# A change to a kernel

A Trainium2 kernel in Tile. Each change is traced through the code before it is run; then its result is given, and at the end why.

## The inputs

From the reference program:

~~~python
D_MODEL = 1024
BATCH = 1
SEQ = 256
DEPTH = 2
N_A = (DEPTH + 1) // 2
N_B = DEPTH // 2
HEAD_DIM = 64
A_GROUPS = 3
A_HEADS_PER_GROUP = 5
A_HEADS = A_GROUPS * A_HEADS_PER_GROUP
A_WIDTH = A_HEADS * HEAD_DIM
DILATED_PATTERNS = ((128, 1), (512, 4), (2048, 16))
QUERY_BLOCK = 128
ROT_DIM = HEAD_DIM // 4
ROPE_THETA = 500000.0
NEG_INF = -1e30
CHUNK = 128
GMLP_HALF = 2 * D_MODEL
GMLP_GROUPS = 8
N_EXPERT_GROUPS = 4
EXPERTS_PER_GROUP = 4
N_EXPERTS = N_EXPERT_GROUPS * EXPERTS_PER_GROUP
TOP_K_INNER = 2
D_EXPERT = 256
EPS = 1e-6
kernel_name = "hybrid_dilated_attn_gmlp_hmoe_encoder"
_drawn_inputs = setup_inputs
def setup_inputs(seed: int = 0) -> dict:
    key = jax.random.key(seed)
    ks = jax.random.split(key, 24)
    f32 = jnp.float32
    def nrm(k, shape, fan_in, s=1.0):
        return jax.random.normal(k, shape, f32) * (s * fan_in ** -0.5)
    def gain(k, shape):
        return 1.0 + 0.02 * jax.random.normal(k, shape, f32)
    D = D_MODEL
    return {
        "x": jax.random.normal(ks[0], (BATCH, SEQ, D), f32),
        "c": jax.random.normal(ks[1], (BATCH, D), f32),
        "norm_mix": gain(ks[2], (DEPTH, D)),
        "norm_ffn": gain(ks[3], (DEPTH, D)),
        "w_ada": nrm(ks[4], (DEPTH, D, 6 * D), D, 0.5),
        "b_ada": 0.01 * jax.random.normal(ks[5], (DEPTH, 6 * D), f32),
        "a_w_qkv": nrm(ks[6], (N_A, D, 3 * A_WIDTH), D),
        "a_w_o": nrm(ks[7], (N_A, A_WIDTH, D), A_WIDTH),
        "b_w_in": nrm(ks[8], (N_B, D, 2 * GMLP_HALF), D),
        "b_v_gain": gain(ks[9], (N_B, GMLP_HALF)),
        "b_w_s": nrm(ks[10], (N_B, GMLP_GROUPS, CHUNK, CHUNK), CHUNK),
        "b_b_s": 1.0 + 0.01 * jax.random.normal(ks[11], (N_B, GMLP_GROUPS, CHUNK), f32),
        "b_w_o": nrm(ks[12], (N_B, GMLP_HALF, D), GMLP_HALF),
        "r_w_group": nrm(ks[13], (DEPTH, D, N_EXPERT_GROUPS), D),
        "r_b_group": 0.01 * jax.random.normal(ks[14], (DEPTH, N_EXPERT_GROUPS), f32),
        "r_w_expert": nrm(ks[15], (DEPTH, N_EXPERT_GROUPS, D, EXPERTS_PER_GROUP), D),
        "r_b_expert": 0.01 * jax.random.normal(ks[16], (DEPTH, N_EXPERT_GROUPS, EXPERTS_PER_GROUP), f32),
        "e_w_gate": nrm(ks[17], (DEPTH, N_EXPERTS, D, D_EXPERT), D),
        "e_w_up": nrm(ks[18], (DEPTH, N_EXPERTS, D, D_EXPERT), D),
        "e_w_down": nrm(ks[19], (DEPTH, N_EXPERTS, D_EXPERT, D), D_EXPERT),
        "final_norm": gain(ks[20], (D,)),
    }
def setup_inputs(seed=0):
    import zlib
    import numpy as np
    out = dict(_drawn_inputs(seed))
    spreads = {}
    factors = {'norm_mix': 4.728,
     'norm_ffn': 3.771,
     'b_ada': 2.864,
     'b_v_gain': 8.0,
     'b_b_s': 8.0,
     'r_b_group': 5.013,
     'r_b_expert': 8.0,
     'final_norm': 2.951}
    for name, (base, spread) in spreads.items():
        noise = np.random.default_rng([zlib.crc32(name.encode()), seed]).standard_normal(out[name].shape)
        drawn = base * np.exp(spread * noise) if base else spread * noise
        out[name] = __import__('jax').numpy.asarray(drawn.astype(out[name].dtype))
    for name, factor in factors.items():
        out[name] = (out[name] * factor).astype(out[name].dtype)
    return out
~~~

## The kernel

This version passes the check below. Parts that the changes do not touch are left out, as marked.

~~~python
from contextlib import ExitStack
import concourse.bass as bass
import concourse.tile as tile
from concourse import mybir
from concourse._compat import with_exitstack
F32 = mybir.dt.float32
F32R = mybir.dt.float32r
BF16 = mybir.dt.bfloat16
I32 = mybir.dt.int32
U32 = mybir.dt.uint32
AF = mybir.ActivationFunctionType
OP = mybir.AluOpType
AX = mybir.AxisListType
PSUM = bass.MemoryType.PSUM
P = 128
D = 1024
T = 256
DC = D // P
NB = T // P
NH = 15
HD = 64
NE = 16
CAP = 64
# ... lines 24 to 29 stand in the diff
def encoder(ctx: ExitStack, tc: tile.TileContext, a: dict, out: bass.AP, dbg=None):
# ... lines 31 to 42 stand in the diff
        return t
    def bank(name, shape=(P, 512)):
        return ps.tile(list(shape), F32, name=name, tag="b", bufs=4)
    def bank2(name, shape=(P, 1024)):
        return ps.tile(list(shape), F32, name=name, tag="s", bufs=2)
    mm = nc.tensor.matmul
    V, S, G = nc.vector, nc.scalar, nc.gpsimd
    def rows(src, n):
        return bass.AP(tensor=src.tensor, offset=src.offset, ap=[[0, P], [1, n]])
    X = [const.tile([P, D], F32, name=f"X{b}") for b in range(NB)]
    cact = const.tile([P, D], F32, name="cact")
    for b in range(NB):
        nc.sync.dma_start(X[b], a["x"][b * P:(b + 1) * P, :])
    nc.scalar.dma_start(cact, rows(a["c"], D))
    cst = const.tile([P, C_N], F32, name="cst")
    nc.scalar.dma_start(cst, a["cst"])
    cols = const.tile([P, K_N], F32, name="cols")
    nc.scalar.dma_start(cols, a["cols"])
    wr = const.tile([P, 2, DC, 32], F32, name="wr")
# ... lines 62 to 64 left out
    ident = cst[:, C_ID:C_ID + P]
    iota = cst[:, C_IOTA:C_IOTA + CAP]
    iota4 = cst[:, C_I4:C_I4 + 4]
    junk = const.tile([P, D], BF16, name="junk")
    nhalf = const.tile([P, 1], F32, name="nhalf")
# ... lines 70 to 74 left out
    zeros = const.tile([P, 512], BF16, name="zeros")
# ... lines 76 to 95 left out
    def gains(l, f, j0, j1):
# ... lines 97 to 102 left out
        for j in [slice(j0, j1)]:
# ... lines 104 to 106 left out
            V.tensor_tensor(b[:, j], modc[l][:, o(sh)], cols[:, o(kb + sh)], op=OP.add)
    def row_gate(l, f):
        c0 = 40 if f else 16
        col = sm.tile([P, DC], F32, name="gcol")
        V.tensor_tensor(col, modc[l][:, c0:c0 + 8], cols[:, K_B + 48 * l + c0:K_B + 48 * l + c0 + 8], op=OP.add)
        g = const.tile([P, D], F32, name=f"gt{l}{f}", tag="gt", bufs=2)
        for h in range(2):
            p = bank("pgt", (P, 4, P))
            for j in range(4):
                nc.tensor.transpose(p[:, j, :], col[:, 4 * h + j:4 * h + j + 1].to_broadcast([P, P]), ident)
            S.activation(g[:, h * 512:(h + 1) * 512], p.rearrange("p a b -> p (a b)"), AF.Copy)
        gt[l, f] = g
    def ada(n):
        for _ in range(n):
            if ada_next[0] >= 48:
                return
            l, i = divmod(ada_next[0], 24)
            ada_next[0] += 1
            w = load("wada", a["w_ada"][l, i])
            for h, c in enumerate(ada_cols(l, i)):
                V.scalar_tensor_tensor(junk, w[:, h * D:(h + 1) * D], 1.0, cact, op0=OP.mult, op1=OP.mult,
# ... lines 128 to 147 stand in the diff
            p = bank("ptr", (P, 4, P))
# ... lines 149 to 250 stand in the diff
            for g in range(3):
                i = 3 * h + g
# ... lines 253 to 269 stand in the diff
                PT[h] = big("PT", (P, 6, T))
            e = prob.pop(s)
            for u in range(2):
                p = bank("pP", (P, 3, P))
# ... lines 274 to 284 stand in the diff
                c = i // 2
                if i % 2 == 0:
                    pav[c] = bank("pav", (P, T))
                r = slice((i % 2) * HD, (i % 2) * HD + HD)
                for kb in range(NB):
                    mm(pav[c][r, :], VV[:, kb, i * HD:(i + 1) * HD], PT[h][:, 2 * POS[g] + kb, :],
# ... lines 291 to 433 stand in the diff
        xlo = big("xlo", (P, NB, D), F32R)
        hT = big("hT", (P, DC, T))
        for b in range(NB):
            r = rstd_of(X[b], b)
            V.tensor_scalar_mul(xnf[:, b, :], X[b], r)
            def evac(b, h, p):
                for j in range(4):
                    k = 4 * h + j
                    o = hT[:, k, b * P:(b + 1) * P]
                    if j % 2:
                        S.activation(o, p[:, j, :], AF.Identity, bias=bb[:, k:k + 1], scale=g[:, k:k + 1])
                    else:
                        V.tensor_scalar(o, p[:, j, :], g[:, k:k + 1], bb[:, k:k + 1], op0=OP.mult, op1=OP.add)
            transpose_rows(xnf[:, b, :], b, evac)
        for b in range(NB):
            S.activation(xhi[:, b, :], xnf[:, b, :], AF.Copy)
            G.tensor_tensor(xlo[:, b, :], xnf[:, b, :], xhi[:, b, :].bitcast(F32), op=OP.subtract)
        pl = bank("pl", (P, T))
        for k in range(DC):
# ... lines 453 to 459 stand in the diff
            nc.tensor.transpose(pt[:, b, :], lt[:, b * P:(b + 1) * P], ident)
        L = sm.tile([P, NB, 32], F32, name="L", bufs=1)
        V.tensor_reduce(L, pt.rearrange("p b (t c) -> p b c t", t=4), axis=AX.X, op=OP.add)
        rbl = rb[:, None, 20 * l:20 * l + 20].to_broadcast([P, NB, 20])
        V.tensor_tensor(LG[:, :, 0:4], L[:, :, 0:4], rbl[:, :, 0:4], op=OP.add)
        V.tensor_tensor(L[:, :, 4:20], L[:, :, 4:20], rbl[:, :, 4:20], op=OP.add)
        m8 = sm.tile([P, 2, NB, 8], F32, name="m8", bufs=1)
        i8 = sm.tile([P, 2, NB, 8], U32, name="i8", bufs=1)
        for b in range(NB):
            V.max(m8[:, 0, b, :], LG[:, b, :])
        for b in range(NB):
            V.max_index(i8[:, 0, b, :], m8[:, 0, b, :], LG[:, b, :])
        fi = sm.tile([P, 3, NB], F32, name="fi", bufs=1)
        V.tensor_copy(fi[:, 0, :], i8[:, 0, :, 0])
        ohg = sm.tile([P, NB, 4], F32, name="ohg", bufs=1)
        i4 = iota4[:, None, :].to_broadcast([P, NB, 4])
        V.tensor_tensor(ohg, i4, fi[:, 0, :, None].to_broadcast([P, NB, 4]), op=OP.is_equal)
        tmp = sm.tile([P, NB, 4, 4], F32, name="tmp", bufs=1)
        for b in range(NB):
            V.tensor_tensor(tmp[:, b], L[:, b, 4:20].rearrange("p (g e) -> p e g", e=4),
                            ohg[:, b, None, :].to_broadcast([P, 4, 4]), op=OP.mult)
# ... lines 481 to 501 left out
        V.tensor_tensor(rk, pr, af, op=OP.mult)
# ... lines 503 to 540 left out
        V.scalar_tensor_tensor(nx, mc[:, 0, :], 3 * CAP + 0.5, mc[:, 1, :], op0=OP.is_gt, op1=OP.add)
        self_ = sel.rearrange("p b e c -> p b (e c)")
        sgf = sg.rearrange("p b e c -> p b (e c)")
        xeT, wts, pgu = {}, {}, {}
        def gather(q, part=None):
            if not part:
                xeT[q] = big("xeT", (P, DC, T))
            for h in range(4) if part is None else (2 * part, 2 * part + 1):
                p = bank("pg", (P, 2, T))
                for u in range(2):
                    d = 2 * h + u
                    for b in range(NB):
                        for xi, x_ in enumerate((xhi, xlo)):
                            mm(p[:, u, :], x_[:, b, d * P:(d + 1) * P], self_[:, b, q * T:(q + 1) * T],
                               start=(b == 0 and xi == 0), stop=(b == 1 and xi == 1), skip_group_check=True)
                for u in range(2):
                    d = 2 * h + u
                    if u:
                        S.activation(xeT[q][:, d, :], p[:, u, :], AF.Identity, bias=bb[:, d:d + 1],
                                     scale=g[:, d:d + 1])
                    else:
                        V.tensor_scalar(xeT[q][:, d, :], p[:, u, :], g[:, d:d + 1], bb[:, d:d + 1],
# ... lines 563 to 569 stand in the diff
            for e in range(2):
                wts[p][e] = load("wdn", a["e_dn"][l, 2 * p + e], (P, 2, D))
        def gate_up(p, o, x, c0, k0, k1):
            for k in range(k0, k1):
                for e in range(2):
                    mm(o[e * CAP:(e + 1) * CAP, :], x[:, k, c0 + e * CAP:c0 + (e + 1) * CAP],
                       wts[p][e, k // 4][:, (k % 4) * 512:(k % 4 + 1) * 512], start=(k == 0), stop=(k == 7),
                       skip_group_check=True)
        def slots(src):
            t = bank("pst", (P, T))
            for b in range(NB):
# ... lines 581 to 591 stand in the diff
        def turn(s):
# ... lines 593 to 603 stand in the diff
                    for e in range(2):
                        mm(t[e * CAP:(e + 1) * CAP, :], at[:, f, e * CAP:(e + 1) * CAP],
                           wts[p][e][:, f, n * 512:(n + 1) * 512], start=(f == 0), stop=(f == 1),
                           skip_group_check=True)
                sl = slice(n * 512, (n + 1) * 512)
                S.activation(hi[:, sl], t, AF.Copy)
                V.tensor_tensor(lo[:, sl], t, hi[:, sl].bitcast(F32), op=OP.subtract)
            return hi, lo
        y = [bank2("y") for b in range(NB)]
        def scatter(st, Y, first, last):
            for b in range(NB):
                for xi in range(2):
                    for n in range(2):
                        mm(y[b][:, n * 512:(n + 1) * 512], st[:, b * P:(b + 1) * P],
                           Y[xi][:, n * 512:(n + 1) * 512], start=(first and xi == 0),
                           stop=(last and xi == 1), skip_group_check=True)
        def extra(p):
            v = nc.values_load(nx[0:1, p:p + 1], min_val=0, max_val=3)
            with tc.If(v > 0):
                rx = sm.tile([P, NB, 2], F32, name="rx", bufs=1)
# ... lines 624 to 631 stand in the diff
                        V.tensor_tensor(gx[:, b], sx[:, b].bitcast(F32),
# ... lines 633 to 639 stand in the diff
                            for xi, x_ in enumerate((xhi, xlo)):
                                mm(t, x_[:, b, d * P:(d + 1) * P], sxf[:, b, :], start=(b == 0 and xi == 0),
                                   stop=(b == 1 and xi == 1))
                        V.tensor_scalar(xe[:, d, :], t, g[:, d:d + 1], bb[:, d:d + 1], op0=OP.mult, op1=OP.add)
                    gs_, st = slots(lambda b: gxf[:, b, :])
                    o = bank("pgux")
                    gate_up(p, o, xe, 0, 0, 8)
                    scatter(st, down(p, turn(activate(o, gs_))), False, False)
        gather(0)
        nxt = slots(lambda b: sgf[:, b, 0:P])
        for b in range(NB):
            for n in range(2):
# ... lines 652 to 660 stand in the diff
                nxt = slots(lambda b: sgf[:, b, (p + 1) * P:(p + 2) * P])
            if p < 6:
                gather(p // 2 + 1, p % 2)
            at = turn(act)
# ... lines 665 to 683 stand in the diff
    for b in range(NB):
        r = rstd_of(X[b], b)
        o = big("o", (P, D))
        V.scalar_tensor_tensor(o, X[b], r, fn, op0=OP.mult, op1=OP.mult)
        nc.sync.dma_start(out[b * P:(b + 1) * P, :], o)
def _layout(np, i):
    f = lambda n: np.asarray(i[n])
    ada = f("w_ada").transpose(0, 2, 1).reshape(2, 6, DC, P, D)
    tiles = []
    for s in (0, 3):
        tiles.append(np.stack([ada[:, s], ada[:, s + 1]], axis=3))
        tiles.append(ada[:, s + 2].reshape(2, 4, 2, P, D).transpose(0, 1, 3, 2, 4))
    w_ada = np.concatenate(tiles, axis=1).reshape(2, 24, P, 2 * D)
    perm = [g * 5 + h for h in range(5) for g in range(3)]
    qkv = f("a_w_qkv")[0].reshape(D, 3, NH, HD)[:, :, perm, :].reshape(DC, P, 3, NH * HD)
    w_qk = qkv[:, :, 0:2].reshape(DC, P, 2 * NH * HD)
    w_v = qkv[:, :, 2].reshape(4, 2, P, NH * HD).transpose(0, 2, 1, 3)
    w_o = f("a_w_o")[0].reshape(NH, HD, D)[perm].reshape(NH * HD, D)
    w_in = f("b_w_in")[0].reshape(2, 4, P, 2, 4, 512)
    w_in = w_in[:, :, :, ::-1].transpose(3, 4, 0, 2, 1, 5).reshape(16, P, 2048)
    w_s = f("b_w_s")[0].transpose(2, 0, 1)
    b_wo = f("b_w_o")[0].reshape(8, 2, P, D).transpose(0, 2, 1, 3)
    gu = np.stack([f("e_w_gate"), f("e_w_up")], axis=3).reshape(2, NE, 2, 4, P, 512)
    e_gu = gu.transpose(0, 1, 2, 4, 3, 5).reshape(2, NE, 2, P, 2048)
    e_dn = f("e_w_down").reshape(2, NE, 2, P, D).transpose(0, 1, 3, 2, 4).reshape(2, NE, P, 2048)
# ... lines 709 to 716 left out
    cst = np.zeros((P, C_N), np.float32)
# ... lines 718 to 729 left out
    mask = np.where(ok, np.float32(0), np.float32(NEG)).reshape(NB, P, 768).transpose(1, 0, 2)
    r = dict(x=f("x")[0], c=f("c"), w_ada=w_ada, w_qk=w_qk, w_v=w_v, w_o=w_o, w_in=w_in, w_s=w_s,
             b_s=f("b_b_s").reshape(1, D), b_wo=b_wo, e_gu=e_gu, e_dn=e_dn, w_r=w_r, rb=rb, cols=cols, cst=cst,
             mask=mask, final_norm=f("final_norm").reshape(1, D))
# ... lines 734 to 746 left out
~~~

## The check

Each version is built for the chip and then run in the instruction-level simulator with its race detector on. The run must end, and the outputs must be finite and agree with the reference within bounds. A version can fail by a data race, a semaphore race, a deadlock, NaN or inf, wrong values, a read of memory that it has not written, or a refusal by the build. The simulator fills memory that was never written with NaN and refuses most reads of bytes that still belong to an earlier tile. Tile gives a tile its slot at its first write; tiles of one tag take their slots in the order in which the code first writes them, while other ready work may be reordered; a deadlock over slots is found when the kernel is built.

## Change 1, to the kernel above

~~~diff
--- before.py
+++ after.py
@@ -24,6 +24,7 @@
 NEG = -1e30
 EPS = 1e-6
 POS = (0, 2, 1)
+W8, W4, K1 = 17, 6, 10
 C_ID, C_TRI, C_IOTA, C_I4, C_COS, C_SIN, C_N = 0, 128, 256, 320, 324, 340, 356
 K_B, K_NORM, K_VG, K_N = 0, 96, 128, 144
 @with_exitstack
@@ -31,12 +32,21 @@
     nc = tc.nc
     ctx.enter_context(tc.manual_schedule())
     const = ctx.enter_context(tc.tile_pool(name="const", bufs=1))
-    w8 = ctx.enter_context(tc.tile_pool(name="w8", bufs=16))
-    w4 = ctx.enter_context(tc.tile_pool(name="w4", bufs=2))
+    w8 = ctx.enter_context(tc.tile_pool(name="w8", bufs=W8))
+    w4 = ctx.enter_context(tc.tile_pool(name="w4", bufs=W4))
+    k1 = ctx.enter_context(tc.tile_pool(name="k1", bufs=K1))
     sm = ctx.enter_context(tc.tile_pool(name="sm", bufs=3))
     ps = ctx.enter_context(tc.tile_pool(name="ps", bufs=1, space=PSUM))
     def big(name, shape=(P, 2048), dt=F32):
         return w8.tile(list(shape), dt, name=name, tag="w8")
+    def mid(name, shape=(P, D), dt=F32):
+        return w4.tile(list(shape), dt, name=name, tag="w4")
+    def small(name, shape=(P, T), dt=F32):
+        return k1.tile(list(shape), dt, name=name, tag="k1")
+    def warm(n):
+        p = bank("warm")
+        for _ in range(n):
+            mm(p, zeros[:, 0:P], zeros, start=True, stop=True)
     def load(name, src, shape=(P, 2048)):
         t = big(name, shape)
         nc.sync.dma_start(t, src)
@@ -128,20 +138,16 @@
                                        accum_out=modc[l][:, c:c + 1])
             if i == 7 and l > 0:
                 gains(l, 0, 0, 8)
-            elif i == 11:
-                row_gate(l, 0)
             elif i == 19:
                 gains(l, 1, 0, 8)
-            elif i == 23:
-                row_gate(l, 1)
     def ada_to(n):
         ada(n - ada_next[0])
-    def rstd_of(src, b, square=True):
-        ss = sm.tile([P, 1], F32, name="ss")
-        S.activation(junk, src, AF.Square, accum_out=ss)
+    def rstd_of(src, b):
+        ss = sm.tile([P, 2], F32, name="ss")
+        S.activation(junk, src, AF.Square, scale=1.0 / 32.0, accum_out=ss[:, 0:1])
+        V.tensor_scalar_add(ss[:, 1:2], ss[:, 0:1], EPS)
         r = sm.tile([P, 1], F32, name="rstd")
-        G.tensor_scalar(r, ss, 1.0 / D, EPS, op0=OP.mult, op1=OP.add)
-        G.tensor_tensor(r, r, nhalf, op=OP.pow)
+        G.tensor_tensor(r, ss[:, 1:2], nhalf, op=OP.pow)
         return r
     def transpose_rows(xn, b, evac):
         for h in range(2):
@@ -149,102 +155,107 @@
             for j in range(4):
                 nc.tensor.transpose(p[:, j, :], xn[:, (4 * h + j) * P:(4 * h + j + 1) * P], ident)
             evac(b, h, p)
-    def split(w, n):
-        hi = w4.tile([P, D], F32R, name="whi")
-        lo = w4.tile([P, D], F32R, name="wlo")
-        S.activation(hi[:, :n], w, AF.Copy)
-        V.tensor_tensor(lo[:, :n], w, hi[:, :n].bitcast(F32), op=OP.subtract)
+    def split(w, n, eng, m=P):
+        hi, lo = mid("whi", dt=F32R), mid("wlo", dt=F32R)
+        S.activation(hi[:m, :n], w, AF.Copy)
+        eng.tensor_tensor(lo[:m, :n], w, hi[:m, :n].bitcast(F32), op=OP.subtract)
         return hi, lo
     def residual(y, g, b):
+        t = mid("rt")
         for n in range(2):
             sl = slice(n * 512, (n + 1) * 512)
-            t = sm.tile([P, 512], F32, name="rt", bufs=2)
-            V.tensor_tensor(t, y[:, sl], g[:, sl], op=OP.mult)
-            V.tensor_tensor(X[b][:, sl], X[b][:, sl], t, op=OP.add)
+            V.tensor_tensor(t[:, sl], y[:, sl], g[:, sl], op=OP.mult)
+            (V if n else G).tensor_tensor(X[b][:, sl], X[b][:, sl], t[:, sl], op=OP.add)
+    def three(x, w):
+        return ((x[0], w[0]), (x[0], w[1]), (x[1], w[0]))
     def attention():
         xnT = big("xnT", (P, DC, T))
         for b in range(NB):
             r = rstd_of(X[b], b)
-            xn = big("xn", (P, D))
+            xn = mid("xn")
             V.tensor_scalar_mul(xn, X[b], r)
             def evac(b, h, p):
                 S.activation(xnT[:, 4 * h:4 * h + 4, b * P:(b + 1) * P], p, AF.Copy)
             transpose_rows(xn, b, evac)
-        hhi = big("hhi", (P, DC, T), F32R)
-        hlo = big("hlo", (P, DC, T), F32R)
+        hx = (big("hhi", (P, DC, T), F32R), big("hlo", (P, DC, T), F32R))
         pq = {(b, n): bank("pq") for b in range(NB) for n in range(2)}
         pk = [bank2("pk") for b in range(NB)]
         def acc(b, n):
             return pq[b, n][:, :480] if n < 2 else pk[b][:, (n - 2) * 512:(n - 2) * 512 + 480]
+        def project(o, j, w):
+            for b in range(NB):
+                for i, (x_, w_) in enumerate(three(hx, w)):
+                    for n in range(2):
+                        mm(o(b, n), x_[:, j, b * P:(b + 1) * P], w_[:, n * 480:(n + 1) * 480],
+                           start=(j == 0 and i == 0), stop=(j == 7 and i == 2))
         for j in range(DC):
             ada(1)
             gains(0, 0, j, j + 1)
             g, bb = GS[0, 0]
-            h = sm.tile([P, T], F32, name="hj", bufs=2)
+            h = small("hj")
             V.tensor_scalar(h, xnT[:, j, :], g[:, j:j + 1], bb[:, j:j + 1], op0=OP.mult, op1=OP.add)
-            S.activation(hhi[:, j, :], h, AF.Copy)
-            V.tensor_tensor(hlo[:, j, :], h, hhi[:, j, :].bitcast(F32), op=OP.subtract)
+            S.activation(hx[0][:, j, :], h, AF.Copy)
+            V.tensor_tensor(hx[1][:, j, :], h, hx[0][:, j, :].bitcast(F32), op=OP.subtract)
             w = load("wqk", a["w_qk"][j], (P, 1920))
             for u in range(2):
-                hi, lo = split(w[:, u * 960:(u + 1) * 960], 960)
-                for b in range(NB):
-                    for xi, (x_, ws) in enumerate(((hhi, (hi, lo)), (hlo, (hi,)))):
-                        for wi, w_ in enumerate(ws):
-                            for n in range(2):
-                                mm(acc(b, 2 * u + n), x_[:, j, b * P:(b + 1) * P], w_[:, n * 480:(n + 1) * 480],
-                                   start=(j == 0 and xi == 0 and wi == 0), stop=(j == 7 and xi == 1))
+                ws = split(w[:, u * 960:(u + 1) * 960], 960, V if u else G)
+                project(lambda b, n: acc(b, 2 * u + n), j, ws)
+        wv = {0: load("wv", a["w_v"][0], (P, 2, 960))}
+        vs = {0: split(wv[0][:, 0, :], 960, G)}
         QK = [big("QK", (P, 30, HD)) for b in range(NB)]
-        for b in range(NB):
-            qf = QK[b].rearrange("p h d -> p (h d)")
-            for n in range(4):
-                if n % 2:
-                    V.tensor_copy(qf[:, n * 480:(n + 1) * 480], acc(b, n))
-                else:
-                    S.activation(qf[:, n * 480:(n + 1) * 480], acc(b, n), AF.Copy)
+        for u in range(2):
+            for b in range(NB):
+                qf = QK[b].rearrange("p h d -> p (h d)")
+                for n in (2 * u, 2 * u + 1):
+                    if n % 2:
+                        V.tensor_copy(qf[:, n * 480:(n + 1) * 480], acc(b, n))
+                    else:
+                        S.activation(qf[:, n * 480:(n + 1) * 480], acc(b, n), AF.Copy)
         pv = {(b, n): bank("pv") for b in range(NB) for n in range(2)}
         VV = big("VV", (P, NB, 960))
-        wv = None
+        QT = [big("QT", (P, 8, T)) for _ in range(2)]
+        def rope(b):
+            r1, r2 = QK[b][:, :, 0:8], QK[b][:, :, 8:16]
+            cos = cst[:, None, C_COS + 8 * b:C_COS + 8 * b + 8].to_broadcast([P, 30, 8])
+            sin = cst[:, None, C_SIN + 8 * b:C_SIN + 8 * b + 8].to_broadcast([P, 30, 8])
+            t = mid("rope", (P, 4, 30, 8))
+            V.tensor_tensor(t[:, 0], r1, cos, op=OP.mult)
+            V.tensor_tensor(t[:, 1], r2, sin, op=OP.mult)
+            V.tensor_tensor(t[:, 2], r2, cos, op=OP.mult)
+            V.tensor_tensor(t[:, 3], r1, sin, op=OP.mult)
+            V.tensor_tensor(r1, t[:, 0], t[:, 1], op=OP.subtract)
+            V.tensor_tensor(r2, t[:, 2], t[:, 3], op=OP.add)
+        def turn_qk(b, u):
+            p = bank2("pT", (P, 8, P))
+            for c in range(8):
+                w = P if c < 7 else HD
+                src = QK[b].rearrange("p h d -> p (h d)")[:, u * 960 + c * P:u * 960 + c * P + w]
+                nc.tensor.transpose(p[:w, c, :], src, ident)
+            sl = slice(b * P, (b + 1) * P)
+            S.activation(QT[u][:, 0:7, sl], p[:, 0:7, :], AF.Copy)
+            V.tensor_copy(QT[u][:HD, 7, sl], p[:HD, 7, :])
         for j in range(DC):
-            if j % 2 == 0:
-                wv = load("wv", a["w_v"][j // 2], (P, 2, 960))
-            hi, lo = split(wv[:, j % 2, :], 960)
-            for b in range(NB):
-                for xi, (x_, ws) in enumerate(((hhi, (hi, lo)), (hlo, (hi,)))):
-                    for wi, w_ in enumerate(ws):
-                        for n in range(2):
-                            mm(pv[b, n][:, :480], x_[:, j, b * P:(b + 1) * P], w_[:, n * 480:(n + 1) * 480],
-                               start=(j == 0 and xi == 0 and wi == 0), stop=(j == 7 and xi == 1))
-            if j in (1, 2):
-                b = j - 1
-                r1, r2 = QK[b][:, :, 0:8], QK[b][:, :, 8:16]
-                cos = cst[:, None, C_COS + 8 * b:C_COS + 8 * b + 8].to_broadcast([P, 30, 8])
-                sin = cst[:, None, C_SIN + 8 * b:C_SIN + 8 * b + 8].to_broadcast([P, 30, 8])
-                t = sm.tile([P, 4, 30, 8], F32, name="rope", bufs=1)
-                V.tensor_tensor(t[:, 0], r1, cos, op=OP.mult)
-                V.tensor_tensor(t[:, 1], r2, sin, op=OP.mult)
-                V.tensor_tensor(t[:, 2], r2, cos, op=OP.mult)
-                V.tensor_tensor(t[:, 3], r1, sin, op=OP.mult)
-                V.tensor_tensor(r1, t[:, 0], t[:, 1], op=OP.subtract)
-                V.tensor_tensor(r2, t[:, 2], t[:, 3], op=OP.add)
+            if j + 1 < DC:
+                if (j + 1) % 2 == 0:
+                    wv[j + 1] = load("wv", a["w_v"][(j + 1) // 2], (P, 2, 960))
+                vs[j + 1] = split(wv[(j + 1) // 2 * 2][:, (j + 1) % 2, :], 960, G)
+            project(lambda b, n: pv[b, n][:, :480], j, vs.pop(j))
+            if j < 2:
+                rope(j)
+            elif 3 <= j < 7:
+                turn_qk((j - 3) % 2, (j - 3) // 2)
+            if j % 2:
+                ada(1)
         mask = load("mask", a["mask"], (P, NB, 768))
-        QT = [big("QT", (P, 8, T)) for _ in range(2)]
-        for b in range(NB):
-            for u in range(2):
-                p = bank2("pT", (P, 8, P))
-                for c in range(8):
-                    w = P if c < 7 else HD
-                    src = QK[b].rearrange("p h d -> p (h d)")[:, u * 960 + c * P:u * 960 + c * P + w]
-                    nc.tensor.transpose(p[:w, c, :], src, ident)
-                sl = slice(b * P, (b + 1) * P)
-                S.activation(QT[u][:, 0:7, sl], p[:, 0:7, :], AF.Copy)
-                V.tensor_copy(QT[u][:HD, 7, sl], p[:HD, 7, :])
         for b in range(NB):
             for n in range(2):
-                S.activation(VV[:, b, n * 480:(n + 1) * 480], pv[b, n][:, :480], AF.Copy)
-        ohi = big("ohi", (P, 8, T), F32R)
-        olo = big("olo", (P, 8, T), F32R)
-        pav = {}
-        PT, prob = {}, {}
+                o = VV[:, b, n * 480:(n + 1) * 480]
+                if n:
+                    V.tensor_copy(o, pv[b, n][:, :480])
+                else:
+                    S.activation(o, pv[b, n][:, :480], AF.Copy)
+        ox = (big("ohi", (P, 8, T), F32R), big("olo", (P, 8, T), F32R))
+        pav, PT, prob, tot = {}, {}, {}, {}
         def score(s):
             h, qb = divmod(s, 2)
             p = bank2("pS")
@@ -253,17 +264,18 @@
                 r = slice((i % 2) * HD, (i % 2) * HD + HD)
                 mm(p[:, POS[g] * T:(POS[g] + 1) * T], QT[0][r, i // 2, qb * P:(qb + 1) * P], QT[1][r, i // 2, :],
                    start=True, stop=True)
-            e = big("prob", (P, 768))
-            V.tensor_tensor(e, p[:, :768], mask[:, qb, :], op=OP.add)
-            mx = sm.tile([P, 1], F32, name="mx")
-            V.tensor_reduce(mx, e, axis=AX.X, op=OP.max)
-            V.tensor_scalar_mul(mx, mx, -0.125)
-            tot = sm.tile([P, 1], F32, name="tot")
-            S.activation(e, e, AF.Exp, bias=mx, scale=0.125, accum_out=tot)
+            return p
+        def soften(s, p):
+            e = mid("prob", (P, 768))
+            mn = sm.tile([P, 1], F32, name="mn")
+            V.tensor_tensor_reduce(e, p[:, :768], mask[:, s % 2, :], -0.125, -NEG, OP.add, OP.min, mn)
+            tot[s] = sm.tile([P, 1], F32, name="tot")
+            S.activation(e, e, AF.Exp, bias=mn, scale=-1.0, accum_out=tot[s])
+            prob[s] = e
+        def normalise(s):
             ri = sm.tile([P, 1], F32, name="ri")
-            V.reciprocal(ri, tot)
-            G.tensor_scalar(e, e, ri, None, op0=OP.mult)
-            prob[s] = e
+            V.reciprocal(ri, tot.pop(s))
+            V.tensor_scalar_mul(prob[s], prob[s], ri)
         def turn(s):
             h, qb = divmod(s, 2)
             if qb == 0:
@@ -274,11 +286,7 @@
                 for c in range(3):
                     k = (3 * u + c) * P
                     nc.tensor.transpose(p[:, c, :], e[:, k:k + P], ident)
-                o = PT[h][:, 3 * u:3 * u + 3, qb * P:(qb + 1) * P]
-                if u:
-                    V.tensor_copy(o, p)
-                else:
-                    S.activation(o, p, AF.Copy)
+                S.activation(PT[h][:, 3 * u:3 * u + 3, qb * P:(qb + 1) * P], p, AF.Copy)
         def values(h):
             for g in range(3):
                 i = 3 * h + g
@@ -291,143 +299,170 @@
                        start=(kb == 0), stop=(kb == NB - 1), skip_group_check=True)
                 if i % 2 == 1 or i == NH - 1:
                     w = P if i % 2 else HD
-                    S.activation(ohi[:w, c, :], pav[c][:w, :], AF.Copy)
-                    V.tensor_tensor(olo[:w, c, :], pav[c][:w, :], ohi[:w, c, :].bitcast(F32), op=OP.subtract)
-        score(0)
-        for s in range(10):
-            if s + 1 < 10:
-                score(s + 1)
-            turn(s)
-            if s % 2:
-                values(s // 2)
+                    S.activation(ox[0][:w, c, :], pav[c][:w, :], AF.Copy)
+                    V.tensor_tensor(ox[1][:w, c, :], pav[c][:w, :], ox[0][:w, c, :].bitcast(F32), op=OP.subtract)
+        wo = {}
+        def load_wo(i):
+            if i < 3:
+                wo[i] = load("wo", a["w_o"][2 * i * P:(2 * i + 2) * P, :].rearrange("(k p) d -> p k d", p=P), (P, 2, D))
+            else:
+                wo[i] = big("wo", (P, 2, D))
+                nc.sync.dma_start(wo[i][:, 0, :], a["w_o"][6 * P:7 * P, :])
+                nc.sync.dma_start(wo[i][:HD, 1, :], a["w_o"][7 * P:7 * P + HD, :])
+        def split_wo(c):
+            m = P if c < 7 else HD
+            return split(wo[c // 2][:m, c % 2, :], D, G, m)
+        for s in range(13):
+            if s < 10:
+                p = score(s)
+            if 2 <= s < 12:
+                turn(s - 2)
+            if 1 <= s < 11:
+                normalise(s - 1)
+            if s < 10:
+                soften(s, p)
+            if s >= 4 and s % 2 == 0:
+                values((s - 4) // 2)
+            if s in (6, 10):
+                load_wo(s // 4 - 1)
+        row_gate(0, 0)
+        y = [bank2("y") for b in range(NB)]
+        ws = {0: split_wo(0)}
+        for c in range(8):
+            m = P if c < 7 else HD
+            if c + 1 < 8:
+                if c + 1 in (4, 6):
+                    load_wo((c + 1) // 2)
+                ws[c + 1] = split_wo(c + 1)
+            if c < 7:
+                for b in range(NB):
+                    proj_out(y, b, ox, ws[c], c, m, c == 0, False)
             ada(1)
-        y = [bank2("y") for b in range(NB)]
-        wo = None
-        for c in range(8):
-            w = P if c < 7 else HD
-            if c == 7:
-                wo = load("wo", a["w_o"][c * P:c * P + w, :], (w, D))
-                wc = wo
-            else:
-                if c % 2 == 0:
-                    wo = load("wo", a["w_o"][c * P:(c + 1 + (c < 6)) * P, :].rearrange("(k p) d -> p k d", p=P),
-                              (P, 2 if c < 6 else 1, D))
-                wc = wo[:, c % 2, :]
-            hi = w4.tile([P, D], F32R, name="whi")
-            lo = w4.tile([P, D], F32R, name="wlo")
-            S.activation(hi[:w], wc, AF.Copy)
-            V.tensor_tensor(lo[:w], wc, hi[:w].bitcast(F32), op=OP.subtract)
-            for b in range(NB):
-                for xi, (x_, ws) in enumerate(((ohi, (hi, lo)), (olo, (hi,)))):
-                    for wi, w_ in enumerate(ws):
-                        for n in range(2):
-                            mm(y[b][:, n * 512:(n + 1) * 512], x_[:w, c, b * P:(b + 1) * P],
-                               w_[:w, n * 512:(n + 1) * 512],
-                               start=(c == 0 and xi == 0 and wi == 0), stop=(c == 7 and xi == 1))
-        ada_to(12)
-        for b in range(NB):
+        for b in range(NB):
+            proj_out(y, b, ox, ws[7], 7, HD, False, True)
             residual(y[b], gt[0, 0], b)
+    def proj_out(y, b, x, w, c, m, first, last):
+        for i, (x_, w_) in enumerate(three(x, w)):
+            for n in range(2):
+                mm(y[b][:, n * 512:(n + 1) * 512], x_[:m, c, b * P:(b + 1) * P], w_[:m, n * 512:(n + 1) * 512],
+                   start=(first and i == 0), stop=(last and i == 2))
     def gating():
         g, bb = GS[1, 0]
-        hhi = big("hhi", (P, DC, T), F32R)
-        hlo = big("hlo", (P, DC, T), F32R)
+        hx = (big("hhi", (P, DC, T), F32R), big("hlo", (P, DC, T), F32R))
         for b in range(NB):
             r = rstd_of(X[b], b)
-            xn = big("xn", (P, D))
+            xn = mid("xn")
             V.tensor_scalar_mul(xn, X[b], r)
             def evac(b, h, p):
+                t = mid("hk", (P, 4, P))
                 for j in range(4):
                     k = 4 * h + j
-                    t = sm.tile([P, P], F32, name="hk")
-                    V.tensor_scalar(t, p[:, j, :], g[:, k:k + 1], bb[:, k:k + 1], op0=OP.mult, op1=OP.add)
-                    o = hhi[:, k, b * P:(b + 1) * P]
-                    S.activation(o, t, AF.Copy)
-                    V.tensor_tensor(hlo[:, k, b * P:(b + 1) * P], t, o.bitcast(F32), op=OP.subtract)
+                    if j % 2:
+                        S.activation(t[:, j, :], p[:, j, :], AF.Identity, bias=bb[:, k:k + 1], scale=g[:, k:k + 1])
+                    else:
+                        V.tensor_scalar(t[:, j, :], p[:, j, :], g[:, k:k + 1], bb[:, k:k + 1],
+                                        op0=OP.mult, op1=OP.add)
+                o = hx[0][:, 4 * h:4 * h + 4, b * P:(b + 1) * P]
+                S.activation(o, t, AF.Copy)
+                V.tensor_tensor(hx[1][:, 4 * h:4 * h + 4, b * P:(b + 1) * P], t, o.bitcast(F32), op=OP.subtract)
             transpose_rows(xn, b, evac)
+        win, ws = {}, {}
+        def fetch(i):
+            if i < 32:
+                t = i // 2
+                if i % 2 == 0:
+                    win[t] = load("win", a["w_in"][t])
+                ws[i] = split(win[t][:, (i % 2) * D:(i % 2 + 1) * D], D, G if i % 2 else V)
+                if i % 2:
+                    del win[t]
         vv = [big("vv") for b in range(NB)]
+        st = [sm.tile([P, 4, 6], F32, name="bst") for b in range(NB)]
+        fetch(0)
         for n in range(4):
             pv = [bank("pvv") for b in range(NB)]
-            for kk in range(2):
-                w = load("win", a["w_in"][2 * n + kk])
-                for k2 in range(2):
-                    hi, lo = split(w[:, k2 * D:(k2 + 1) * D], D)
-                    for k in range(2):
-                        kc = 4 * kk + 2 * k2 + k
-                        for b in range(NB):
-                            for xi, (x_, ws) in enumerate(((hhi, (hi, lo)), (hlo, (hi,)))):
-                                for wi, w_ in enumerate(ws):
-                                    mm(pv[b], x_[:, kc, b * P:(b + 1) * P], w_[:, k * 512:(k + 1) * 512],
-                                       start=(kc == 0 and xi == 0 and wi == 0), stop=(kc == 7 and xi == 1))
-                ada(1)
+            for q in range(4):
+                i = 4 * n + q
+                fetch(i + 1)
+                w = ws.pop(i)
+                for k in range(2):
+                    kc = 2 * q + k
+                    for b in range(NB):
+                        for u, (x_, w_) in enumerate(three(hx, w)):
+                            mm(pv[b], x_[:, kc, b * P:(b + 1) * P], w_[:, k * 512:(k + 1) * 512],
+                               start=(kc == 0 and u == 0), stop=(kc == 7 and u == 2))
             for b in range(NB):
                 S.activation(vv[b][:, n * 512:(n + 1) * 512], pv[b], AF.Gelu)
+                V.bn_stats(st[b][:, n, :], vv[b][:, n * 512:(n + 1) * 512])
+            ada(1)
+        for b in range(NB):
+            mv = sm.tile([P, 2], F32, name="bmv")
+            V.bn_aggr(mv, st[b].rearrange("p a b -> p (a b)"))
+            r = sm.tile([P, 2], F32, name="lrs")
+            V.tensor_scalar_add(r[:, 0:1], mv[:, 1:2], EPS)
+            G.tensor_tensor(r[:, 1:2], r[:, 0:1], nhalf, op=OP.pow)
+            V.tensor_scalar(vv[b], vv[b], mv[:, 0:1], r[:, 1:2], op0=OP.subtract, op1=OP.mult)
         wsb = load("wsb", a["w_s"], (P, 8, P))
-        bsb = load("bsb", rows(a["b_s"], D), (P, 8, P))
-        uT = [big("uT", (P, 8, T)) for _ in range(2)]
-        for n in range(4):
-            pu = [bank("pu", (P, 2, T)) for _ in range(2)]
-            for kk in range(2):
-                w = load("win", a["w_in"][8 + 2 * n + kk])
-                for k2 in range(2):
-                    hi, lo = split(w[:, k2 * D:(k2 + 1) * D], D)
-                    for k in range(2):
-                        kc = 4 * kk + 2 * k2 + k
-                        for f in range(4):
-                            for wi, (w_, xs) in enumerate(((hi, (hhi, hlo)), (lo, (hhi,)))):
-                                for xi, x_ in enumerate(xs):
-                                    mm(pu[f // 2][:, f % 2, :], w_[:, k * 512 + f * P:k * 512 + (f + 1) * P],
-                                       x_[:, kc, :], start=(kc == 0 and wi == 0 and xi == 0 and f % 2 == 0),
-                                       stop=(kc == 7 and wi == 1), skip_group_check=True)
-                ada(1)
-            for u in range(2):
-                c = 4 * n + 2 * u
-                S.activation(uT[c // 8][:, c % 8:c % 8 + 2, :], pu[u], AF.Gelu)
-            if n == 0:
-                for b in range(NB):
-                    st = sm.tile([P, 4, 6], F32, name="bst")
-                    for q in range(4):
-                        V.bn_stats(st[:, q, :], vv[b][:, q * 512:(q + 1) * 512])
-                    mv = sm.tile([P, 2], F32, name="bmv")
-                    V.bn_aggr(mv, st.rearrange("p a b -> p (a b)"))
-                    r = sm.tile([P, 1], F32, name="lrs")
-                    G.tensor_scalar(r, mv[:, 1:2], EPS, None, op0=OP.add)
-                    G.tensor_tensor(r, r, nhalf, op=OP.pow)
-                    V.tensor_scalar(vv[b], vv[b], mv[:, 0:1], r, op0=OP.subtract, op1=OP.mult)
-        y = [bank2("y") for b in range(NB)]
+        bsb = mid("bsb", (P, 8, P))
+        nc.sync.dma_start(bsb, rows(a["b_s"], D))
+        gx = ([big("ghi", (P, 8, T), F32R) for _ in range(2)], [big("glo", (P, 8, T), F32R) for _ in range(2)])
+        uT = {}
         def gate_chunk(c):
             p = bank("pvs", (P, T))
             for b in range(NB):
                 mm(p[:, b * P:(b + 1) * P], vv[b][:, c * P:(c + 1) * P], wsb[:, c // 2, :], start=True, stop=True)
-            t = sm.tile([P, NB, P], F32, name="gch")
+            t = small("gch", (P, NB, P))
             V.scalar_tensor_tensor(t, p.rearrange("p (b q) -> p b q", b=NB), cols[:, K_VG + c:K_VG + c + 1],
                                    bsb[:, c // 2:c // 2 + 1, :].to_broadcast([P, NB, P]), op0=OP.mult, op1=OP.add)
             tf = t.rearrange("p b q -> p (b q)")
-            V.tensor_tensor(tf, tf, uT[c // 8][:, c % 8, :], op=OP.mult)
-            ghi = sm.tile([P, T], F32R, name="ghi")
-            glo = sm.tile([P, T], F32R, name="glo")
-            S.activation(ghi, tf, AF.Copy)
-            V.tensor_tensor(glo, tf, ghi.bitcast(F32), op=OP.subtract)
-            return ghi, glo
-        nxt = gate_chunk(0)
-        w = None
+            V.tensor_tensor(tf, tf, uT[c // 4][:, c % 4, :], op=OP.mult)
+            hi = gx[0][c // 8][:, c % 8, :]
+            S.activation(hi, tf, AF.Copy)
+            V.tensor_tensor(gx[1][c // 8][:, c % 8, :], tf, hi.bitcast(F32), op=OP.subtract)
+        for n in range(4):
+            pu = [bank("pu", (P, 2, T)) for _ in range(2)]
+            for q in range(4):
+                i = 16 + 4 * n + q
+                fetch(i + 1)
+                w = ws.pop(i)
+                for k in range(2):
+                    kc = 2 * q + k
+                    for f in range(4):
+                        for u, (x_, w_) in enumerate(three(hx, w)):
+                            mm(pu[f // 2][:, f % 2, :], w_[:, k * 512 + f * P:k * 512 + (f + 1) * P], x_[:, kc, :],
+                               start=(kc == 0 and u == 0 and f % 2 == 0), stop=(kc == 7 and u == 2),
+                               skip_group_check=True)
+                if n > 0:
+                    gate_chunk(4 * (n - 1) + q)
+            uT[n] = mid("uT", (P, 4, T))
+            for u in range(2):
+                S.activation(uT[n][:, 2 * u:2 * u + 2, :], pu[u], AF.Gelu)
+            ada(1)
+        y = [bank2("y") for b in range(NB)]
+        wo, ws = {}, {}
+        def fetch_o(c):
+            if c < 16:
+                if c % 2 == 0:
+                    wo[c // 2] = load("bwo", a["b_wo"][c // 2], (P, 2, D))
+                ws[c] = split(wo[c // 2][:, c % 2, :], D, G if c % 2 else V)
+        fetch_o(0)
         for c in range(16):
-            ghi, glo = nxt
-            if c % 2 == 0:
-                w = load("bwo", a["b_wo"][c // 2], (P, 2, D))
-            hi, lo = split(w[:, c % 2, :], D)
-            if c + 1 < 16:
-                nxt = gate_chunk(c + 1)
-            for b in range(NB):
-                for xi, (x_, ws) in enumerate(((ghi, (hi, lo)), (glo, (hi,)))):
-                    for wi, w_ in enumerate(ws):
-                        for n in range(2):
-                            mm(y[b][:, n * 512:(n + 1) * 512], x_[:, b * P:(b + 1) * P],
-                               w_[:, n * 512:(n + 1) * 512],
-                               start=(c == 0 and xi == 0 and wi == 0), stop=(c == 15 and xi == 1))
-        ada_to(36)
-        for b in range(NB):
+            fetch_o(c + 1)
+            if c == 0:
+                gate_chunk(12)
+            if 2 <= c < 5:
+                gate_chunk(11 + c)
+            xg = (gx[0][c // 8], gx[1][c // 8])
+            for b in range(NB):
+                if c < 15:
+                    proj_out(y, b, xg, ws[c], c % 8, P, c == 0, False)
+            if c in (6, 8, 10, 12):
+                ada(1)
+            if c == 13:
+                row_gate(1, 0)
+        for b in range(NB):
+            proj_out(y, b, xg, ws[15], 7, P, False, True)
             residual(y[b], gt[1, 0], b)
-    def experts(l):
+    def experts(l, fill):
         g, bb = GS[l, 1]
         xnf = big("xnf", (P, NB, D))
         xhi = big("xhi", (P, NB, D), F32R)
@@ -453,7 +488,7 @@
             q = k % 4
             mm(pl[q * 32:(q + 1) * 32, :], wr[:, l, k, :], hT[:, k, :], start=(k < 4), stop=(k >= 4),
                skip_group_check=True)
-        lt = sm.tile([P, T], F32, name="lt", bufs=1)
+        lt = small("lt")
         S.activation(lt, pl, AF.Copy)
         pt = bank("plt", (P, NB, P))
         for b in range(NB):
@@ -563,7 +598,6 @@
                                         op0=OP.mult, op1=OP.add)
         def weights(p):
             wts[p] = {}
-            pgu[p] = bank("pgu")
             for k2 in range(2):
                 for e in range(2):
                     wts[p][e, k2] = load("wgu", a["e_gu"][l, 2 * p + e, k2])
@@ -581,11 +615,11 @@
                 nc.tensor.transpose(t[:, b * P:(b + 1) * P], src(b), ident)
             gs_ = sm.tile([P, 1], F32, name="gs", bufs=4)
             S.activation(junk[:, :T], t, AF.Copy, accum_out=gs_)
-            st = sm.tile([P, T], F32R, name="ST", bufs=4)
+            st = small("ST", dt=F32R)
             V.tensor_scalar(st, t, 0.0, None, op0=OP.is_gt)
             return gs_, st
         def activate(o, gs_):
-            s = sm.tile([P, T], F32, name="silu", bufs=2)
+            s = small("silu")
             S.activation(s, o[:, 0:T], AF.Silu)
             V.scalar_tensor_tensor(s, o[:, T:2 * T], gs_, s, op0=OP.mult, op1=OP.mult)
             return s
@@ -593,11 +627,11 @@
             t = bank("pat", (P, 2, P))
             for f in range(2):
                 nc.tensor.transpose(t[:, f, :], s[:, f * P:(f + 1) * P], ident)
-            o = sm.tile([P, 2, P], F32, name="atT", bufs=2)
+            o = small("atT", (P, 2, P))
             V.tensor_copy(o, t)
             return o
         def down(p, at):
-            hi, lo = w4.tile([P, D], F32R, name="whi"), w4.tile([P, D], F32R, name="wlo")
+            hi, lo = mid("yhi", dt=F32R), mid("ylo", dt=F32R)
             for n in range(2):
                 t = bank("pd")
                 for f in range(2):
@@ -624,8 +658,8 @@
                 V.tensor_copy(rx, rk[:, :, 2 * p:2 * p + 2])
                 with tc.For_i(0, v, 1):
                     V.tensor_scalar_add(rx, rx, -float(CAP))
-                    sx = sm.tile([P, NB, 2, CAP], F32R, name="sx", bufs=1)
-                    gx = sm.tile([P, NB, 2, CAP], F32, name="gx", bufs=1)
+                    sx = small("sx", (P, NB, 2, CAP), F32R)
+                    gx = small("gx", (P, NB, 2, CAP))
                     for b in range(NB):
                         V.tensor_tensor(sx[:, b], iota[:, None, :].to_broadcast([P, 2, CAP]),
                                         rx[:, b, :, None].to_broadcast([P, 2, CAP]), op=OP.is_equal)
@@ -633,7 +667,7 @@
                                         gf[:, b, 2 * p:2 * p + 2, None].to_broadcast([P, 2, CAP]), op=OP.mult)
                     sxf = sx.rearrange("p b e c -> p b (e c)")
                     gxf = gx.rearrange("p b e c -> p b (e c)")
-                    xe = big("xe", (P, DC, P))
+                    xe = mid("xe", (P, DC, P))
                     for d in range(DC):
                         t = bank("pgx", (P, P))
                         for b in range(NB):
@@ -652,9 +686,10 @@
                 mm(y[b][:, n * 512:(n + 1) * 512], zeros[:, 0:P], zeros, start=True, stop=False,
                    skip_group_check=True)
         prev = None
+        weights(0)
         for p in range(8):
             gs_, st = nxt
-            weights(p)
+            pgu[p] = bank("pgu")
             gate_up(p, pgu[p], xeT[p // 2], (p % 2) * P, 0, 8)
             act = activate(pgu[p], gs_)
             if p + 1 < 8:
@@ -665,19 +700,22 @@
             if prev:
                 scatter(*prev, False, False)
             prev = (st, down(p, at))
+            if p < 7:
+                weights(p + 1)
+            ada(fill[p])
             extra(p)
+            if p == 5:
+                row_gate(l, 1)
         scatter(*prev, False, True)
         for b in range(NB):
             residual(y[b], gt[l, 1], b)
     attention()
     if dbg: dbg("X_attn", X)
-    ada_to(32)
-    experts(0)
+    experts(0, (2, 2, 2, 2, 1, 1, 1, 1))
     if dbg: dbg("X_moe0", X)
     gating()
     if dbg: dbg("X_gate", X)
-    ada_to(48)
-    experts(1)
+    experts(1, (1, 1, 1, 1, 0, 0, 0, 0))
     if dbg: dbg("X_moe1", X)
     fn = const.tile([P, D], F32, name="fn", tag="gt", bufs=2)
     nc.scalar.dma_start(fn, rows(a["final_norm"], D))
~~~

### Trace

1. The diff, in order:
   - Constants and pools: `w8` goes from 16 to 17 slots of 8 KiB. `w4` becomes one shared tag "w4" with 6 slots of 4 KiB. New `k1` has 10 slots of 1 KiB. New helpers are `mid`, `small` and `warm`, the last with no printed call.
   - `ada` loses both `row_gate` calls. `rstd_of` folds 1/1024 into the Square scale.
   - `split` takes an engine and a row count; `residual` uses a `mid` tile and GpSimd.
   - Attention: V weights prefetched, transposes moved into the V loop, softmax as a 13-trip pipeline, new `wo` loading.
   - Gating: prefetch by `fetch`, `uT` and `bsb` in `mid`, `gx` in four `big` tiles.
   - Experts: tiles move to `small` and `mid`. `weights(0)` is hoisted, then `weights(p + 1)` and `ada(fill[p])` come before `extra(p)`.

2. Space. `w8` grows 8 KiB, `w4` goes from 16 (two names, two slots) to 24 KiB, `k1` adds 10 KiB: +26 KiB. The removed `sm` tiles are rt 4096, hj 2048, rope 3840, hk 1536, gch, ghi and glo 3072 each, lt 1024, ST 4096, silu 2048, atT 2048, sx 1024, gx 1024 = 32000 bytes. The total shrinks. Closed.

3. Does `row_gate` meet finished columns? Items 0–7 run in the QK loop and 8–11 at odd j of the V loop, so 12 precede `row_gate(0, 0)`. Eight out-projection trips make 20, so i == 19 has set the gains for `experts(0)`. Its fill makes 24 after p = 1 and 32 at the end; `row_gate(0, 1)` at p == 5 is covered. Gating adds 4 + 4 + 4 = 44 (items 32–35 precede c == 13), and the last fill reaches 48 at p = 3. The "gt" tag has two slots, and each third user follows the residual that frees one. Closed.

4. `rstd_of`: (x/32)² summed is the sum over 1024, since D = 1024. `ss[:, 0:1]` is written by ScalarE, `ss[:, 1:2]` by VectorE, then read by GpSimd, all in SBUF. Closed.

5. Softmax: taking the operands as scale then initial value, e = -0.125(s + mask) and mn = min e starting from 1e30. `exp(-e + mn)` is then the usual shifted exponential. Only `p` is in PSUM, so the Trainium skill's PSUM page, which allows a VectorE instruction one PSUM tensor input, is kept. Whether that argument order is right is not printed. Trips: s = 0 scores and softens; s = 4 turns 2, normalises 3, softens 4 and runs `values(0)` after turns 0 and 1; s = 12 runs `values(4)` after turn 9 at s = 11. At most three `prob` tiles are live. Closed apart from the signature.

6. Attention matmuls: `pq` fills the four "b" banks and `pk` the two pairs; both are evacuated before `pv` and `pT`. `turn_qk` runs at j = 3..6 as (0,0), (1,0), (0,1), (1,1), after ropes at j = 0, 1. For c = 7 only 64 rows of `wo[3][:, 1]` are loaded, split and multiplied (`m` = HD). Each output bank of `project` and `proj_out` has one start, at i == 0. Closed.

7. GpSimd operands: `split` with G reads SBUF weights, and in `residual` the PSUM read `y[:, sl]` stays on V while G adds only `X` and `t`. Closed.

8. Gating `mid` slots: at n = 1, q = 1 the live tiles are `bsb`, `uT[0]`, `ws[21]` (2) and `ws[22]` (2): six of six. `ws[20]` was read by matmuls already in front. In the output loop `bsb`, `uT[3]` and two pairs again make six. Gate chunks 0–11 run in n = 1..3, 12 at c = 0, 13–15 at c = 2..4, each before its use. `start` on f % 2 == 0 clears the bank's bits, so f odd overwrites first. Closed, tightly.

9. Experts, `w8` slots. Does `weights(1)` fit beside what `extra(0)` still reads?
   - The order in trip p = 0 is `weights(0)` (before the loop), `gate_up`, `gather(1, 0)`, `down(0)`, `weights(1)`, `ada(2)`, `extra(0)`.
   - `weights` takes four "wgu" tiles and two "wdn" tiles: six slots.
   - `extra(0)` calls `gate_up(p, o, xe, 0, 0, 8)` and `down(p, ...)`, which read `wts[0][e, k // 4]` and `wts[0][e]`. All six tiles of `wts[0]` are held past `weights(1)`.
   - `xeT[0]` is read again at p = 1 and `xeT[1]` has been written by `gather(1, 0)`. `xhi` and `xlo` are read by `extra` and later gathers.
   - That is 6 + 2 + 2 = 10 slots, leaving 7 of 17. Six go to `wts[1]` and one to "wada", if nothing else is in `w8`.

10. Where are `sel` and `sg`? Their allocations are in lines left out, but their size follows from `"p b e c"`: 2 × 16 × 64 = 2048 elements. `sg` pairs with fp32 `ident` in a transpose and `sel` with F32R operands in matmuls, so each is 8192 bytes. Could they sit outside `w8` in the passing kernel?
    - There `w8` is 131072 bytes and `w4` 16384.
    - Printed `const` tiles, the one-element `nhalf` aside: X 8192, cact 4096, cst 1424, cols 576, wr 2048, junk 2048, zeros 1024, gt 8192 = 27600.
    - The `sm` tiles of step 2 are 32000. Sum: 207056.
    - The Trainium skill's SBUF page gives about 208 KiB usable. About 5,800 bytes are left, less than one such tile. Both are therefore in `w8`, and later gathers and `slots` read them.

11. Recount at `weights(1)`: 10 + 2 = 12 held, 5 free, 6 wanted. The second "wdn" load has no slot until a tile of `wts[0]` is released, and that release follows `extra(0)`. The "wada" loads of `ada(fill[0])` come behind it in the tag's order of first writes.

12. Could reordering let `extra(0)` run first? It writes no `w8` tile itself, since `xe` is now `mid`. But `slots` in it does `S.activation(junk[:, :T], t, AF.Copy, accum_out=gs_)`, and `ada` before it writes the same `junk` with `V.scalar_tensor_tensor(junk, w[...], ...)`. The write-after-write order puts `extra(0)` behind `ada`. `ada` waits for "wada", "wada" waits behind "wdn", "wdn" waits for `wts[0]`, and `wts[0]` waits for `extra(0)`. The cycle closes. The `If` does not help, because its body is traced whether or not v > 0 at run time.

13. Did the passing order have this? There `weights(p)` came after `extra(p - 1)`, so only one set of six was held: 4 + 2 + 6 + `xe` = 13 of 16. The new order needs 12 + 6 + 1 = 19.

14. Remaining places: `small` holds at most a few ST, silu, atT, sx and gx tiles of 10. `pgu[p]` is allocated in the loop before `gate_up`. No further fault appears.

15. The slot cycle at p = 0 of `experts(0)` does not depend on data or schedule and would be found at build time. The unseen signature in step 5 is a lesser risk. The forecast is a deadlock over `w8` slots.

Verdict before the run: it deadlocks (chance of passing: 5 in 100).

### Result

The version deadlocked.

~~~text
DeadlockException: Deadlock detected!
Tile wdn_1528 (needed by I-1529, InstDMACopy from kernel.py::52) is waiting for a slot of tag 'w8' of pool 'w8' (bufs=17); all of that tag's slots are held by sel_1338, sg_1359, wdn_1443, wdn_1445, wdn_1526, wgu_1435, wgu_1437, wgu_1439, wgu_1441, wgu_1518, wgu_1520, wgu_1522, wgu_1524, xeT_1379, xeT_1474, xhi_1232, xlo_1233.
If the tiles on a line above must be live at the same time, raise bufs= for their tag or give some of them another tag.
  line 781, in kernel: with tile.TileContext(nc) as tc:
~~~

## Trying a fix

Steps 9 to 12 found this. The message's 17 holders are `sel`, `sg`, `xhi`, `xlo`, two `xeT`, six tiles of `wts[0]`, four new `wgu` and one new `wdn`; `wdn_1528` is the second new one. Repair must keep `wts[p]` through `extra(p)` without needing six more slots.

~~~diff
--- before.py
+++ after.py
@@ -602,4 +602,5 @@
                 for e in range(2):
                     wts[p][e, k2] = load("wgu", a["e_gu"][l, 2 * p + e, k2])
+        def weights_dn(p):
             for e in range(2):
                 wts[p][e] = load("wdn", a["e_dn"][l, 2 * p + e], (P, 2, D))
@@ -688,4 +689,5 @@
         prev = None
         weights(0)
+        weights_dn(0)
         for p in range(8):
             gs_, st = nxt
@@ -705,4 +707,6 @@
             ada(fill[p])
             extra(p)
+            if p < 7:
+                weights_dn(p + 1)
             if p == 5:
                 row_gate(l, 1)
~~~

Before `extra(p)` the held tiles are 6 + 6 + 4 = 16 of 17. The last slot serves each `wada` in turn, since its readers do not need `extra(p)`. The two `wdn` loads now follow `extra(p)`, whose readers release `wts[p]`. Four of six prefetch loads stay early, and no space is added. Risks left are the full `mid` count of step 8 and the unprinted signature of `tensor_tensor_reduce`, which the deadlock hid. Chance of passing: 72 in 100.

The patched version passed the check.

The run confirms that the deadlock is gone and that no second fault stops this check; the patched version was not run on a chip. The patch cures the fault: the demand before `extra(p)` falls to the 17 slots there are. It gives up the early load of the two "wdn" tiles. Another place to mend is the call order, with all of `weights(p + 1)` after `extra(p)`, at the price of the early "wgu" loads.

## Why change 1 failed

The deciding rule is stated with the check: a tile takes its slot at its first write, and tiles of one tag are first written in code order. A load placed ahead of the last reader of the tiles whose slots it needs can therefore wait for a release that comes only behind it. Before the change, `weights(p)` opened the next trip, after `extra(p - 1)`, so the readers of the old six tiles always stood in front of the new loads.

On a chip. The build stops while the instructions are being ordered, so no program exists and nothing reaches a chip.

The trace in hindsight. Steps 9 to 11 decided it, and they hold: the message stops at the second "wdn", as step 11 said.

Step 10 inferred the pool of `sel` and `sg` from left-out lines through a byte sum; 27600, 32000 and 207056 all recount, and the message confirms the placement. Step 12's path through `junk` and "wada" is likely, but the message names no blocking reader. The patched version keeps `ada(fill[p])` ahead of `extra(p)` and passes, so that order alone is no deadlock once the slots suffice. Step 13's 13 of 16 and 19 recount.

Step 5's doubt about the `tensor_tensor_reduce` operand order is settled for the simulator: the patched version leaves that line alone and passes.

To carry over. When a prefetch of a multi-tile group is moved ahead of a later reader of the current group, count both groups plus every long-lived tile of that tag against `bufs`. Include conditional bodies such as `extra(p)`, and check whether the release can run before the blocked first write.
